# A change to a kernel

A Trainium2 kernel in raw Bass. Each change is traced through the code before it is run; then its result is given, and at the end why.

## The inputs

From the reference program:

~~~python
D_MODEL = 2048
BATCH = 1
SEQ = 256
DEPTH = 1
N_HEADS = 8
HEAD_DIM = 128
ATTN_DIM = N_HEADS * HEAD_DIM
IDX_HEADS = 16
IDX_DIM = 64
TOPK_MAX = 256
Q_BLOCK = 128
NUM_BUCKETS = 32
MAX_DISTANCE = 128
CONV_CH = 1024
CONV_WIDTH = 31
D_FF = 5632
FFN_RES_WEIGHT = 0.5
EPS = 1e-6
IN_SPLITS = (ATTN_DIM,
             ATTN_DIM,
             ATTN_DIM,
             IDX_HEADS * IDX_DIM,
             IDX_DIM,
             IDX_HEADS,
             2 * CONV_CH,
             2 * D_MODEL)
IN_DIM = int(sum(IN_SPLITS))
IN_OFFSETS = tuple(int(o) for o in np.cumsum(IN_SPLITS)[:-1])
kernel_name = "hybrid_dsa_conformer_gated_macaron"
_drawn_inputs = setup_inputs
def setup_inputs(seed: int = 0) -> dict:
    key = jax.random.key(seed)
    ks = iter(jax.random.split(key, 32))
    f32 = jnp.float32
    def w(shape, fan_in):
        return jax.random.normal(next(ks), (DEPTH,) + shape, f32) * fan_in ** -0.5
    def gain(n):
        return 1.0 + 0.05 * jax.random.normal(next(ks), (DEPTH, n), f32)
    def small(n, s=0.02):
        return s * jax.random.normal(next(ks), (DEPTH, n), f32)
    x = jax.random.normal(next(ks), (BATCH, SEQ, D_MODEL), f32)
    rel_bias = 0.5 * jax.random.normal(next(ks), (NUM_BUCKETS, N_HEADS), f32)
    return {
        "x": x,
        "rel_bias": rel_bias,
        "ffn1_pre_g": gain(D_MODEL),
        "ffn1_wg": w((D_MODEL, D_FF), D_MODEL),
        "ffn1_wu": w((D_MODEL, D_FF), D_MODEL),
        "ffn1_wd": w((D_FF, D_MODEL), D_FF),
        "ffn1_post_g": gain(D_MODEL),
        "mix_pre_g": gain(D_MODEL),
        "w_in": w((D_MODEL, IN_DIM), D_MODEL),
        "b_gate": small(2 * D_MODEL, 0.1),
        "w_o": w((ATTN_DIM, D_MODEL), ATTN_DIM),
        "conv_dw": w((CONV_WIDTH, CONV_CH), CONV_WIDTH),
        "conv_dw_b": small(CONV_CH),
        "conv_ln_g": gain(CONV_CH),
        "conv_ln_b": small(CONV_CH),
        "w_pw2": w((CONV_CH, D_MODEL), CONV_CH),
        "w_out": w((D_MODEL, D_MODEL), D_MODEL),
        "mix_post_g": gain(D_MODEL),
        "ffn2_pre_g": gain(D_MODEL),
        "ffn2_wg": w((D_MODEL, D_FF), D_MODEL),
        "ffn2_wu": w((D_MODEL, D_FF), D_MODEL),
        "ffn2_wd": w((D_FF, D_MODEL), D_FF),
        "ffn2_post_g": gain(D_MODEL),
    }
def setup_inputs(seed=0):
    import zlib
    import numpy as np
    out = dict(_drawn_inputs(seed))
    spreads = {}
    factors = {'conv_ln_b': 4.273, 'ffn2_post_g': 3.581}
    for name, (base, spread) in spreads.items():
        noise = np.random.default_rng([zlib.crc32(name.encode()), seed]).standard_normal(out[name].shape)
        drawn = base * np.exp(spread * noise) if base else spread * noise
        out[name] = __import__('jax').numpy.asarray(drawn.astype(out[name].dtype))
    for name, factor in factors.items():
        out[name] = (out[name] * factor).astype(out[name].dtype)
    return out
~~~

## The kernel

This version passes the check below. Parts that the changes do not touch are left out, as marked.

~~~python
import numpy as np
import concourse.bass as bass
from concourse import mybir
from contextlib import ExitStack
P = 128
D = 2048
SEQ = 256
TT = SEQ // P
KT = D // P
FF = 5632
FT = FF // P
CW = 512
EPS = 1e-6
HEADS, HD = 8, 128
IH, IDIM = 16, 64
CONV = 1024
CT = CONV // P
TAPS = 31
PAD = TAPS - 1
TOPK = 64
BUCKETS = 32
RING = 4
SK = 2
BLK = D // CW
KB = CW // P
NH = 2 * BLK
# ... lines 27 to 31 left out
SPAN = 2 * P + P
RELS = 3 * P - 1
Q_AT, K_AT, V_AT, QI_AT = 0, 1024, 2048, 3072
KI_AT = 4096
GLU_AT = KI_AT + IDIM + IH
GATE_AT = GLU_AT + 2 * CONV
NSMALL = IDIM + IH
UP_CHUNKS = FF // CW
UP_SLABS = 2 * KT // SK
DOWN_SLABS = FT // SK
FFN_LEFT = [2, 2]
FFN_SLABS = UP_CHUNKS * UP_SLABS + BLK * DOWN_SLABS
def mix_chunks():
    plan = [("a0", 8, 0), ("gt0", 8, 1), ("kiwi", 4, None), ("a1", 8, 0), ("gt1", 8, 1)]
    plan += [(f"qk{i}", 8, i % 2) for i in range(6)]
# ... lines 47 to 54 stand in the diff
        table[name] = (at, slabs, buf, None if buf is None else freed[buf])
        at += slabs
        if buf is not None:
            freed[buf] += 1
    return table, at, freed
MIX, MIX_END, MIX_FREED = mix_chunks()
SEVEN = (1, 3, 5, 6)
SUMMED = UP_CHUNKS - 1
DOWN_SEVEN = (9, 11, 13, 15, 17, 19)
EXTRA = (5, 7)
SEVEN_OF = (DOWN_SEVEN, DOWN_SEVEN + EXTRA)
# ... lines 66 to 70 left out
CONVERT = {0: (0,), 1: (1,), 2: (2,), 3: (3, 4), 4: (5,), 5: (6,), 6: (7,), 7: (8,), 8: (9,), 10: (10,)}
SEVENS = len(SEVEN) * SUMMED + len(SEVEN_OF[0]) + len(SEVEN_OF[1])
# ... lines 73 to 80 stand in the diff
M1, M5, M6, M7 = range(4)
C11, C21, C12, C22 = range(4)
S5, S6, S3, S7 = range(4)
Z_SUM, P_SUM, R_SUM = range(3)
def build(nc, x, rel_bias, f1_wg, f1_wu, f1_wd, f1_post, w_in, b_gate, w_o, conv_dw,
# ... lines 86 to 90 left out
    with ctx:
        at = [nc.sbuf_base + (-nc.sbuf_base) % 64]
        WORD = 2048
        def sb(name, shape, dt=f32, over=None):
            size = 4 * int(np.prod(shape[1:]))
            size += -size % 32
            off = at[0] if over is None else over
            if over is None:
                at[0] += size
            return nc.alloc_sbuf_tensor_at(name, shape, dt, offset=off), off
        ident, _ = sb("ident", [P, P])
        mean_w, _ = sb("mean_w", [P, P])
        vec, _ = sb("vec", [P, 80])
        fsq, _ = sb("fsq", [P, TT, BLK])
        stat, _ = sb("stat", [P, 56])
        minus_half, _ = sb("minus_half", [P, 1])
        at[0] += -at[0] % WORD
        wsum, _ = sb("wsum", [P, 3, CW])
        wsum_hi, _ = sb("wsum_hi", [P, 3, CW], f32r)
        res, _ = sb("res", [P, TT, D])
        act_hi, o_act = sb("act_hi", [P, NH, TT, 2, P], f32r)
        act_lo, _ = sb("act_lo", [P, NH, TT, 2, P], f32r)
        fout, _ = sb("fout", [P, NH, TT, HW], over=o_act)
        raw, _ = sb("raw", [P, RING, SK * CW])
        whi, _ = sb("whi", [P, RING, SK * CW], f32r)
        wlo, _ = sb("wlo", [P, RING, SK * CW], f32r)
# ... lines 117 to 119 left out
        h_f, _ = sb("h_f", [P, FT, SEQ], over=o_hlo)
        gpost, o_gpost = sb("gpost", [P, D])
        at[0] += 4 * CW
        nat, o_nat = sb("nat", [P, TT, CW])
        sg, o_sg = sb("sg", [P, TT, CW])
        junk, _ = sb("junk", [P, D], over=o_nat)
        bgate, o_bgate = sb("bgate", [P, 2, CW])
        assert o_bgate == o_sg + 4 * TT * CW
        comb, _ = sb("comb", [P, 4, CW], over=o_sg)
        down_wsum_lo, _ = sb("down_wsum_lo", [P, 3, CW], f32r, over=o_nat - 4 * CW)
# ... lines 130 to 132 left out
        extra_full, _ = sb("extra_full", [P, len(EXTRA), SK, SEQ], over=o_ehi)
        extra_sum, _ = sb("extra_sum", [P, len(EXTRA), 4, P], over=o_elo)
        assert o_elo + 16 * P * len(EXTRA) <= o_dsum
        down_hi, _ = sb("down_hi", [P, len(DOWN_SEVEN), 4, P], f32r, over=o_dsum)
        square_out, _ = sb("square_out", [P, TT, CW], over=o_dsum)
        o_dlo = o_dsum + 16 * P * len(DOWN_SEVEN)
        down_lo, _ = sb("down_lo", [P, len(DOWN_SEVEN), 4, P], f32r, over=o_dlo)
        down_sum, _ = sb("down_sum", [P, len(DOWN_SEVEN), 4, P], over=o_dlo)
        assert o_dlo + 16 * P * len(DOWN_SEVEN) <= o_act + 8 * KT * SEQ
        small, _ = sb("small", [P, TT, NSMALL])
        dwt, _ = sb("dwt", [P, CT, TAPS])
        assert at[0] <= nc.sbuf_usable_end, at[0]
        x_t, _ = sb("x_t", [P, NH, TT, 2, P], over=h_end - 4 * KT * SEQ)
        at[0] = o_h
        asum_hi, _ = sb("asum_hi", [P, len(SEVEN), 4, P], f32r)
        asum_lo, o_asum_lo = sb("asum_lo", [P, len(SEVEN), 4, P], f32r)
        asum, _ = sb("asum", [P, len(SEVEN), 4, P], over=o_asum_lo)
        afull, _ = sb("afull", [P, TT, 2, P])
        wsum_lo, _ = sb("wsum_lo", [P, 3, CW], f32r)
        raw_deep, _ = sb("raw_deep", [P, DEEP - RING, SK * CW])
        assert at[0] <= o_hlo, at[0]
        at[0] = o_h
        conv_in, o_cin = sb("conv_in", [P, CT, PAD + SEQ])
# ... lines 156 to 172 stand in the diff
        conv_lo, _ = sb("conv_lo", [P, CT, SEQ], f32r, over=o_cout)
        attn_hi, _ = sb("attn_hi", [P, HEADS, SEQ], f32r, over=o_qi)
# ... lines 175 to 185 stand in the diff
        chan, _ = sb("chan", [P, 2, SEQ], over=o_pt + 4 * SEQ)
        ki_pad, _ = sb("ki_pad", [P, TT, 2, P], over=o_pt)
        small_t, _ = sb("small_t", [NSMALL, SEQ], over=o_pt + 4 * TT * 2 * P)
        dw_rows, _ = sb("dw_rows", [TAPS, CONV], over=o_gconv)
        onehot, _ = sb("onehot", [BUCKETS, RELS + 1], over=o_gconv + 4096)
        relb, _ = sb("relb", [BUCKETS, HEADS], over=o_gconv + 4096 + 4 * (RELS + 1))
        banks = ctx.enter_context(nc.psum_tensor("banks", [P, 8, CW], f32))
        acc = banks[:].rearrange("p (b t) n -> p b t n", t=TT)
        msc = banks[:, 4:8, :]
        blocks = msc.rearrange("p b (c t) -> p (b c) t", t=SEQ)
# ... lines 196 to 204 left out
        def sem(name):
            return ctx.enter_context(nc.semaphore(name))
        raw_full = [sem(f"raw_full{i}") for i in range(DEEP)]
        hi_ready, lo_ready, mm_done = sem("hi_ready"), sem("lo_ready"), sem("mm_done")
        acc_free = [sem("acc_free0"), sem("acc_free1"), sem("acc_free2")]
# ... lines 210 to 218 left out
        wsum_ready, wsumhi_ready, wsumlo_ready, wsum_used = (
            sem("wsum_ready"), sem("wsumhi_ready"), sem("wsumlo_ready"), sem("wsum_used"))
        pair_added = [sem(f"pair_added{i}") for i in range(RING)]
        outer_copied, combined, silu_ready, hidden_ready = (
            sem("outer_copied"), sem("combined"), sem("silu_ready"), sem("hidden_ready"))
        outsum_ready, outhi_ready, outlo_ready, out_gained = (
            sem("outsum_ready"), sem("outhi_ready"), sem("outlo_ready"), sem("out_gained"))
# ... lines 226 to 241 left out
        dots_ready, relu_ready, score_added, score_masked, sel_ready, mask_ready = (
            sem("dots_ready"), sem("relu_ready"), sem("score_added"), sem("score_masked"),
            sem("sel_ready"), sem("mask_ready"))
        logit_psum, max_ready, exp_ready, prob_ready, pt_psum, pt_ready, pv_psum, athi_ready, atlo_ready = (
# ... lines 246 to 251 stand in the diff
            return (NH + TILED) * (p - 1) + (TILED * t + h + 1 if h < TILED else TILED + h + 1)
        def half_count(p, h, t=TT - 1):
# ... lines 254 to 259 left out
        RSTD, RPOST, TMP, MX, NMX, RSUM, RINV, MAX8 = 0, 2, 4, 8, 12, 16, 20, 32
        ffn_base = [0, MIX_END]
        freed0 = [[0, 0], MIX_FREED]
        LAST = [(FFN_SLABS, 1, BLK - 1), (MIX_END, MIX["out3"][2], BLK - 1), (MIX_END + FFN_SLABS, 1, BLK - 1)]
# ... lines 264 to 272 stand in the diff
            one(1, 1)
            with loop(1, SUMMED // 2) as k:
# ... lines 275 to 288 left out
        def loads_behind_up(f, n):
            return n // RING + 1 - UP_LOADS * (f + 1)
        w_up = [(f1_wg, f1_wu), (f2_wg, f2_wu)]
        w_down = [f1_wd, f2_wd]
        def rows(w):
            return w.rearrange("(k p) n -> p k n", p=P)
# ... lines 295 to 298 left out
        def _(sp):
            def load(j, src, slabs_done, kts=SK, width=CW, deep=False):
                if slabs_done is not None:
                    sp.wait_ge(lo_ready, slabs_done)
                dst, full = raw_slot(j, deep)
                sp.dma_start(dst[:, 0:kts * width].rearrange("p (k n) -> p k n", n=width), src).then_inc(full, 16)
# ... lines 305 to 341 left out
            def chunk(name, w, col, width=CW, kts=SK):
                n0, slabs, _, _ = MIX[name]
                for j in range(slabs):
                    load(j, rows(w)[:, j * kts:(j + 1) * kts, col:col + width], n0 + j - RING + 1, kts, width)
# ... lines 346 to 353 left out
            for i in range(2):
                chunk(f"v{i}", w_in, V_AT + i * CW)
            for i in range(BLK):
# ... lines 357 to 365 stand in the diff
            chunk("out3", w_out, (BLK - 1) * CW)
            ffn(1)
# ... lines 368 to 374 left out
        def _(pool):
# ... lines 376 to 411 left out
            for h in range(HEADS):
                pool.wait_ge(mm_done, MIX["qk0"][0] + 4 * h)
                skew = bass.AP(bias_scratch.tensor, h * RELS, [[1, P], [1, SEQ]])
# ... lines 415 to 428 stand in the diff
            def causal(t, fill_value):
                nc.gpsimd.affine_select(out=t[:, 0:SEQ], in_=t[:, 0:SEQ], compare_op=ALU.is_ge, fill=fill_value,
# ... lines 431 to 454 left out
        def _(act):
# ... lines 456 to 675 left out
            def hi_in(name, j, kts=SK, width=CW):
                n = MIX[name][0] + j
                hi(j, n - RING + 1, loads_behind_up(0, n), kts=kts, width=width)
            def span(name, a, b):
                for j in range(a, b):
                    hi_in(name, j)
            def produced(name):
                n0, slabs, buf, _ = MIX[name]
                act.wait_ge(mm_done, n0 + slabs)
                return buf
# ... lines 686 to 705 left out
            def sigmoid_gate(name, t_out):
                _, _, buf, freed = MIX[name]
                act.wait_ge(acc_free[buf], freed + 1)
                nc.scalar.activation(t_out, t_out, ACT.Sigmoid).then_inc(gate_ready, 1)
# ... lines 710 to 816 left out
            def attend(k):
                if 0 <= k - 2 < HEADS:
                    act.wait_ge(pt_psum, k - 1)
                    if k - 2 >= 2:
                        act.wait_ge(pv_psum, k - 3)
                    nc.scalar.activation(p_t[:, k % 2, :], msc[:, 2, 0:SPAN], ACT.Copy).then_inc(pt_ready, 1)
                if 0 <= k - 3 < HEADS:
                    act.wait_ge(pv_psum, k - 2)
                    nc.scalar.activation(attn_hi[:, k - 3, :], msc[:, 3, SEQ * ((k - 3) % 2):SEQ * ((k - 3) % 2) + SEQ],
                                         ACT.Copy).then_inc(athi_ready, 1)
            def exponentials(k):
                if k < HEADS:
                    lg, s = logit[k % 2], k % 2 * 2
                    act.wait_ge(max_ready, k + 1)
                    nc.scalar.activation(lg[:, 0:SEQ], lg[:, 0:SEQ], ACT.Exp, bias=stat[:, NMX + s:NMX + s + 1],
# ... lines 832 to 851 stand in the diff
                nc.scalar.activation(mix_hi[:, KB * i:KB * i + KB, :], half(i), ACT.Copy).then_inc(mixhi_ready, 1)
# ... lines 853 to 859 stand in the diff
            def out_squares(o, first):
                act.wait_ge(out_gained, o)
# ... lines 862 to 864 left out
            for q in range(KT // SK):
                seven = OUT_SUMMED + OUT_SEVEN.index(q) if q in OUT_SEVEN else None
# ... lines 867 to 888 left out
        def _(dve):
            steps = [0]
            def link(ins):
                steps[0] += 1
                ins.then_inc(dve_step, 1)
                dve.wait_ge(dve_step, steps[0])
# ... lines 895 to 1016 left out
            def ffn(f):
# ... lines 1018 to 1031 left out
                def hidden_of_first():
                    dve.wait_ge(mm_done, base + UP_SLABS)
                    dve.wait_ge(acc_free[0], freed0[f][0] + 1)
                    for t in range(TT):
                        ins = nc.vector.scalar_tensor_tensor(out=nat[:, t, :], in0=acc[:, 1, t, :], scalar=stat[:, RSTD + t:RSTD + t + 1],
                                                             in1=sg[:, t, :], op0=ALU.mult, op1=ALU.mult)
                    ins.then_inc(acc_free[1], 1)
                def hidden(c):
                    dve.wait_ge(silu_ready, SUMMED * f + c)
                    dve.wait_ge(h_psum, UP_CHUNKS * f + c)
                    for t in range(TT):
                        ins = nc.vector.scalar_tensor_tensor(out=nat[:, t, :], in0=comb[:, C12 + t, :], scalar=stat[:, RSTD + t:RSTD + t + 1],
# ... lines 1044 to 1064 left out
                def up_weight_sums(c, q, seven, opens):
# ... lines 1066 to 1068 left out
                    for n in 2 * q, 2 * q + 1:
                        slab, full = raw_slot(n, True)
                        dve.wait_ge(full, 16 * loads_in_up(f, c, n))
                        halves += slab[:, 0:CW], slab[:, CW:2 * CW]
                    b11, b21, b12q, b22 = halves
# ... lines 1074 to 1076 left out
                    sums_of_lower_rows(2 * q, True).then_inc(wsum_ready, 2)
                def weight_sums_lo(seven, low=wsum_lo):
                    dve.wait_ge(wsumhi_ready, seven + 1)
# ... lines 1080 to 1086 stand in the diff
                    dve.wait_ge(combined, combined_count(f, c, 2))
                    nc.vector.tensor_tensor(comb[:, C12:C22 + 1, :], comb[:, C12:C11:-1, :],
                                            comb[:, C22:C22 + 1, :].to_broadcast([P, 2, CW]), ALU.subtract).then_inc(combined, 2)
# ... lines 1090 to 1093 left out
                def summed(c, group):
                    first = isinstance(c, int) and c == 1
                    n0 = base + UP_SLABS * c
# ... lines 1097 to 1212 left out
            def lo_in(name, j, kts=SK, width=CW):
                lo(j, MIX[name][0] + j + 1, kts, width)
# ... lines 1215 to 1229 left out
            def produced(name):
                n0, slabs, buf, _ = MIX[name]
                dve.wait_ge(mm_done, n0 + slabs)
                return buf
# ... lines 1234 to 1245 left out
            def gate_bias(name, g, dst):
                buf = produced(name)
                dve.wait_ge(bgate_full[g % 2], 16 * (g // 2 + 1))
                for t in range(TT):
                    ins = nc.vector.scalar_tensor_tensor(out=dst[:, t, :], in0=acc[:, buf, t, :], scalar=stat[:, RSTD + t:RSTD + t + 1],
                                                         in1=bgate[:, g % 2, :], op0=ALU.mult, op1=ALU.add)
                ins.then_inc(acc_free[buf], 1)
# ... lines 1253 to 1379 left out
            nc.vector.tensor_scalar(addmask[:], addmask[:], MASKED, None, ALU.mult).then_inc(sel_ready, 1)
            dve.wait_ge(bias_full, 32 * HEADS)
            def gate_conv(i):
# ... lines 1383 to 1431 stand in the diff
                dve.wait_ge(raw_full[j % RING], 16 * loads)
                dve.wait_ge(raw_full[(j + 1) % RING], 16 * loads)
                b11, b21, b12, b22 = (raw[:, (j + u) % RING, k * CW:(k + 1) * CW] for u in range(2) for k in range(2))
                nc.vector.tensor_tensor(wsum[:, P_SUM, :], b11, b12, ALU.add).then_inc(wsum_ready, 1)
                dve.wait_ge(wsum_ready, 4 * seven + 1)
                nc.vector.tensor_tensor(wsum[:, R_SUM, :], wsum[:, P_SUM, :], b22, ALU.add).then_inc(wsum_ready, 1)
                nc.vector.tensor_tensor(b12, b12, b22, ALU.add).then_inc(wsum_ready, 1)
# ... lines 1439 to 1445 stand in the diff
                dve.wait_ge(combined, OUT_COMBINED + 2)
                nc.vector.tensor_tensor(comb[:, C12:C22 + 1, :], comb[:, C22:C22 + 1, :].to_broadcast([P, 2, CW]),
# ... lines 1448 to 1454 left out
            n0 = MIX["out1"][0]
# ... lines 1456 to 1488 left out
        def _(pe):
# ... lines 1490 to 1502 left out
            def slab(j, ready, buf, hi_, lo_, first, last, kts=SK, width=CW, opening=False):
                vh, vl = slot_view(whi, j % RING, kts, width), slot_view(wlo, j % RING, kts, width)
                for k in range(kts):
                    kt = first + k
                    o = [acc[:, buf, t, 0:width] for t in range(TT)]
                    if opening and k == 0:
                        pe.wait_ge(first_tile, 1)
                    elif k == opening:
                        pe.wait_ge(hi_ready, ready)
                    for t in range(TT):
                        mm(o[t], k_tile(hi_, kt, t), vh[:, k, :], start=kt == 0, stop=False)
                    for t in range(TT):
                        mm(o[t], k_tile(lo_, kt, t), vh[:, k, :], start=False, stop=False)
                    if k == 0:
                        pe.wait_ge(lo_ready, ready)
                    for t in range(TT):
                        ins = mm(o[t], k_tile(hi_, kt, t), vl[:, k, :], start=False, stop=kt == last)
                ins.then_inc(mm_done, 1)
# ... lines 1521 to 1529 left out
            def transposed(src, block0, tiles, a=0, b=TT, dst=blocks):
                for k in range(tiles):
                    for t in range(a, b):
                        ins = nc.tensor.transpose(dst[:, block0 + k, t * P:(t + 1) * P], src[:, t, k * P:(k + 1) * P], ident[:])
                return ins
# ... lines 1535 to 1684 left out
            def slabs(name, a, b, hi_=act_hi, lo_=act_lo, kts=SK, width=CW):
                n0, count, buf, freed = MIX[name]
                if a == 0:
                    pe.wait_ge(acc_free[buf], freed)
                def args_of(j):
                    return j, n0 + j + 1, buf, hi_, lo_, j * kts, count * kts - 1, kts, width
                ahead = RING if name == f"out{BLK - 1}" else 0
                for j in range(a, b - ahead):
                    slab(*args_of(j))
                if ahead:
                    pe.wait_ge(combined, OUT_COMBINED + 5)
                    last_slabs(2, lambda j: args_of(count - RING + j))
# ... lines 1697 to 1809 left out
            dots(15)
            slabs("gc2", 2, 8)
# ... lines 1812 to 1839 stand in the diff
                    i = OUT_SEVEN.index(q)
                    if i == 0:
                        pe.wait_ge(acc_free[0], MIX["out0"][3] + 1)
                        pe.wait_ge(acc_free[1], MIX["out3"][3])
# ... lines 1844 to 1850 stand in the diff
            pe.wait_ge(combined, OUT_COMBINED + 4)
            slabs("out3", 0, 8, mix_hi, mix_lo)
# ... lines 1853 to 1888 left out
~~~

## The check

Each version is built for the chip and then run in the instruction-level simulator with its race detector on. The run must end, and the outputs must be finite and agree with the reference within bounds. A version can fail by a data race, a semaphore race, a deadlock, NaN or inf, wrong values, a read of memory that it has not written, or a refusal by the build. The simulator fills memory that was never written with NaN and refuses most reads of bytes that still belong to an earlier tile.

## Change 1, to the kernel above

~~~diff
--- before.py
+++ after.py
@@ -47,8 +47,8 @@
     plan += [(f"v{i}", 8, i) for i in range(2)]
     plan += [(f"gc{i}", 8, i % 2) for i in range(BLK)]
     plan += [(f"pw{i}", 4, i % 2) for i in range(BLK)]
-    for i in range(BLK):
-        plan += [(f"ga{i}", 8, 0), (f"wo{i}", 4, 1)]
+    for p in range(BLK // 2):
+        plan += [(f"ga{p}", 16, None), (f"wo{2 * p}", 4, None), (f"wo{2 * p + 1}", 4, None)]
     plan += [("out0", 8, 0), ("out1", 8, None), ("out2", 8, None), ("out3", 8, 1)]
     at, freed, table = FFN_SLABS, list(FFN_LEFT), {}
     for name, slabs, buf in plan:
@@ -73,8 +73,13 @@
 ASUMS = len(SEVEN) + len(DOWN_SEVEN)
 COMBINES = SUMMED + 2
 OUT_SEVEN = (1, 3, 5, 6)
-OUT_SUMMED = SEVENS
-OUT_COMBINED = 5 * COMBINES - 1
+GATE_SEVEN = (3, 5, 6)
+GATE_PAIRS = BLK // 2
+GATE_COMBINED = 5 * COMBINES - 1
+OUT_SUMMED = SEVENS + GATE_PAIRS * len(GATE_SEVEN)
+OUT_COMBINED = GATE_COMBINED + 5 * GATE_PAIRS
+FFN_SUMMED = OUT_SUMMED + len(OUT_SEVEN)
+OUTER = COMBINES + 1 + GATE_PAIRS
 SCRATCH = 2048
 DEEP = 2 * RING
 UP_LOADS = UP_CHUNKS * UP_SLABS // DEEP
@@ -156,17 +161,17 @@
         at[0] += -at[0] % 512
         conv_out, o_cout = sb("conv_out", [P, CT, SEQ])
         qi_t, o_qi = sb("qi_t", [P, IH // 2, SEQ])
-        ki_t, _ = sb("ki_t", [P, 2, SEQ])
+        ki_t, o_ki = sb("ki_t", [P, 2, SEQ])
         q_t, o_q = sb("q_t", [P, HEADS, SEQ])
         k_t, _ = sb("k_t", [P, HEADS, SEQ])
         v_n, _ = sb("v_n", [P, TT, HEADS * HD])
-        bias, _ = sb("bias", [P, HEADS, SPAN])
+        bias, o_bias = sb("bias", [P, HEADS, SPAN])
         gconv, o_gconv = sb("gconv", [P, BLK, TT, CW])
         score, o_score = sb("score", [P, SPAN])
         work, o_work = sb("work", [P, SPAN])
         addmask, _ = sb("addmask", [P, SPAN])
         p_t, o_pt = sb("p_t", [P, 2, SPAN])
-        rel_rows, _ = sb("rel_rows", [HEADS, RELS])
+        rel_rows, o_rel = sb("rel_rows", [HEADS, RELS])
         assert at[0] <= h_end, at[0]
         squares, _ = sb("squares", [P, CT, SEQ], over=o_cin)
         conv_hi, _ = sb("conv_hi", [P, CT, SEQ], f32r, over=o_cin)
@@ -175,11 +180,20 @@
         attn_lo, _ = sb("attn_lo", [P, HEADS, SEQ], f32r, over=o_gpost)
         mix_hi, _ = sb("mix_hi", [P, KT, SEQ], f32r, over=o_q)
         mix_lo, _ = sb("mix_lo", [P, KT, SEQ], f32r, over=o_q + KT * SEQ * 4)
-        out_hi, _ = sb("out_hi", [P, len(OUT_SEVEN), 4, P], f32r, over=o_cin)
-        out_lo, o_olo = sb("out_lo", [P, len(OUT_SEVEN), 4, P], f32r, over=o_cin + 16 * P * len(OUT_SEVEN))
-        out_sum, _ = sb("out_sum", [P, len(OUT_SEVEN), 4, P], over=o_olo)
+        SUM = 16 * P
+        gsum_hi, _ = sb("gsum_hi", [P, len(GATE_SEVEN), 4, P], f32r, over=o_cin)
+        gsum_lo, o_glo = sb("gsum_lo", [P, len(GATE_SEVEN), 4, P], f32r, over=o_cin + SUM * len(GATE_SEVEN))
+        gsum, _ = sb("gsum", [P, len(GATE_SEVEN), 4, P], over=o_glo)
+        gfull, _ = sb("gfull", [P, TT, 2, P], over=o_nat)
+        gate_wsum_lo, _ = sb("gate_wsum_lo", [P, 3, CW], f32r, over=o_score)
+        assert o_score + 12 * CW <= o_rel
+        gbias = [sb("gbias0", [P, CW], over=o_nat - 4 * CW)[0], sb("gbias1", [P, CW], over=o_ki)[0]]
+        out_at = [o_glo + SUM * len(GATE_SEVEN), o_q + 2 * KT * SEQ * 4, o_cin, o_cin + 2 * SUM]
+        assert out_at[0] + 2 * SUM <= o_qi and out_at[1] + 2 * SUM <= o_bias + 4 * HEADS * SPAN
+        out_hi = [sb(f"out_hi{k}", [P, 4, P], f32r, over=a)[0] for k, a in enumerate(out_at)]
+        out_lo = [sb(f"out_lo{k}", [P, 4, P], f32r, over=a + SUM)[0] for k, a in enumerate(out_at)]
+        out_sum = [sb(f"out_sum{k}", [P, 4, P], over=a + SUM)[0] for k, a in enumerate(out_at)]
         out_wsum_lo, _ = sb("out_wsum_lo", [P, 3, CW], f32r, over=o_gconv)
-        assert o_olo + 16 * P * len(OUT_SEVEN) <= o_qi
         relu_d, _ = sb("relu_d", [P, 2, 2 * SEQ], over=o_sg)
         logit = [sb("logit0", [P, SPAN], over=o_score)[0], sb("logit1", [P, SPAN], over=o_work)[0]]
         ln_rstd, _ = sb("ln_rstd", [P, 1, SEQ], over=o_pt)
@@ -246,6 +260,9 @@
             sem("logit_psum"), sem("max_ready"), sem("exp_ready"), sem("prob_ready"), sem("pt_psum"),
             sem("pt_ready"), sem("pv_psum"), sem("athi_ready"), sem("atlo_ready"))
         bgate_full, gate_ready = [sem("bgate_full0"), sem("bgate_full1")], sem("gate_ready")
+        gsum_ready, gsumhi_ready, gsumlo_ready = sem("gsum_ready"), sem("gsumhi_ready"), sem("gsumlo_ready")
+        gbias_full = [sem("gbias_full0"), sem("gbias_full1")]
+        gate_biased, attn_gated = sem("gate_biased"), sem("attn_gated")
         mixed_ready, mixed_psum, mixhi_ready, mixlo_ready = sem("mixed_ready"), sem("mixed_psum"), sem("mixhi_ready"), sem("mixlo_ready")
         ROOT_OF_PHASE = [1, 2 + TT, 3 + 2 * TT]
         def res_count(p, h, t=TT - 1):
@@ -264,9 +281,9 @@
         LAST_ADDS = [(0, 2), (2, 4), (4, 6), (6, 7), (7, 8)]
         LEFT = [FFN_LEFT, MIX_FREED, [n + m for n, m in zip(MIX_FREED, FFN_LEFT)]]
         def seven_before(f, c, i=0):
-            return (SEVENS + len(OUT_SEVEN)) * f + len(SEVEN) * (c - 1) + i
+            return FFN_SUMMED * f + len(SEVEN) * (c - 1) + i
         def down_seven(f, half, i=0):
-            return (SEVENS + len(OUT_SEVEN)) * f + len(SEVEN) * SUMMED + len(DOWN_SEVEN) * half + i
+            return FFN_SUMMED * f + len(SEVEN) * SUMMED + len(DOWN_SEVEN) * half + i
         def combined_count(f, c, n):
             return (OUT_COMBINED + 5) * f + 5 * (c - 1) + n
         def summed_chunks(loop, one):
@@ -357,9 +374,12 @@
                 chunk(f"gc{i}", w_in, GATE_AT + D + i * CW)
             for i in range(BLK):
                 chunk(f"pw{i}", w_pw2, i * CW)
-            for i in range(BLK):
-                chunk(f"ga{i}", w_in, GATE_AT + i * CW)
-                chunk(f"wo{i}", w_o, i * CW)
+            for p in range(GATE_PAIRS):
+                for j in range(2 * KT // SK):
+                    col = GATE_AT + (2 * p + j % 2) * CW
+                    load(j, rows(w_in)[:, j // 2 * SK:j // 2 * SK + SK, col:col + CW], MIX[f"ga{p}"][0] + j - RING + 1)
+                for i in (2 * p, 2 * p + 1):
+                    chunk(f"wo{i}", w_o, i * CW)
             chunk("out0", w_out, 0)
             for j in range(2 * KT // SK):
                 load(j, rows(w_out)[:, j // 2 * SK:j // 2 * SK + SK, bass.ts(1 + j % 2, CW)], MIX["out1"][0] + j - RING + 1)
@@ -415,14 +435,16 @@
                 pool.dma_start(bias[:, h, P:SPAN], skew).then_inc(bias_full, 16)
                 skew = bass.AP(bias_scratch.tensor, h * RELS, [[1, P], [1, P]])
                 pool.dma_start(bias[:, h, 0:P], skew).then_inc(bias_full, 16)
-            gates = [f"gc{i}" for i in range(BLK)] + [f"ga{i}" for i in range(BLK)]
             def load_bgate(g):
                 col = (D if g < BLK else 0) + (g % BLK) * CW
-                if g >= 2:
-                    _, _, buf, freed = MIX[gates[g - 2]]
+                dst = bgate[:, g % 2, :] if g < BLK else gbias[g % 2][:]
+                if 2 <= g < BLK:
+                    _, _, buf, freed = MIX[f"gc{g - 2}"]
                     pool.wait_ge(acc_free[buf], freed + 1)
-                pool.dma_start(bgate[:, g % 2, :], b_gate[col:col + CW].rearrange("(o n) -> o n", o=1)
-                               .to_broadcast([P, CW])).then_inc(bgate_full[g % 2], 16)
+                elif g >= BLK + 2:
+                    pool.wait_ge(gate_biased, g - BLK - 1)
+                pool.dma_start(dst, b_gate[col:col + CW].rearrange("(o n) -> o n", o=1)
+                               .to_broadcast([P, CW])).then_inc((bgate_full if g < BLK else gbias_full)[g % 2], 16)
             load_bgate(0)
             load_bgate(1)
             load_bgate(2)
@@ -832,20 +854,21 @@
                                          accum_out=stat[:, RSUM + s:RSUM + s + 1])
                     nc.scalar.activation(lg[:, SEQ:SPAN], lg[:, SEQ:SPAN], ACT.Exp, bias=stat[:, NMX + s + 1:NMX + s + 2],
                                          accum_out=stat[:, RSUM + s + 1:RSUM + s + 2]).then_inc(exp_ready, 1)
-            for g in range(24):
-                hi_in(f"pw{g // 4}" if g < 16 else "ga0", g % 4 if g < 16 else g - 16)
+            for g in range(16):
+                hi_in(f"pw{g // 4}", g % 4)
                 if g == 5:
                     sigmoid_gate("gc3", gconv[:, 3])
                 if g % 2 == 1 and g >= 3:
                     attend((g - 3) // 2)
                 if g % 2 == 0 and g >= 4:
                     exponentials((g - 4) // 2)
-            for i in range(BLK):
-                span(f"wo{i}", 0, 4)
-                nxt = f"ga{i + 1}" if i < BLK - 1 else "out0"
-                span(nxt, 0, 2)
-                sigmoid_gate(f"ga{i}", sg[:])
-                span(nxt, 2, 8)
+            def gate_sums_hi(i):
+                act.wait_ge(gsum_ready, i + 1)
+                nc.scalar.activation(gsum_hi[:, i], gsum[:, i], ACT.Copy).then_inc(gsumhi_ready, 1)
+            def sigmoid_attn_gate(i):
+                act.wait_ge(gate_biased, i + 1)
+                nc.scalar.activation(comb[:, TT * (i % 2):TT * (i % 2) + TT, :], comb[:, TT * (i % 2):TT * (i % 2) + TT, :], ACT.Sigmoid).then_inc(gate_ready, 1)
+            def mix_split(i):
                 act.wait_ge(mixed_psum, i + 1)
                 if i == 0:
                     act.wait_ge(pv_psum, HEADS)
@@ -853,7 +876,52 @@
                 for k, q in enumerate(OUT_SEVEN):
                     if q // 2 == i:
                         act.wait_ge(outsum_ready, k + 1)
-                        nc.scalar.activation(out_hi[:, k], out_sum[:, k], ACT.Copy).then_inc(outhi_ready, 1)
+                        nc.scalar.activation(out_hi[k][:], out_sum[k][:], ACT.Copy).then_inc(outhi_ready, 1)
+            def gate_pair(p):
+                name = f"ga{p}"
+                for q in range(KT // SK):
+                    seven = OUT_SUMMED - len(GATE_SEVEN) * (GATE_PAIRS - p) + GATE_SEVEN.index(q) if q in GATE_SEVEN else None
+                    hi_in(name, 2 * q)
+                    if p == 0 and q < 2:
+                        exponentials(6 + q)
+                    if p == 0 and q == 2:
+                        gate_sums_hi(0)
+                    if p == 0 and q == 3:
+                        attend(10)
+                    if p == 0 and q == 4:
+                        gate_sums_hi(1)
+                    if q in GATE_SEVEN:
+                        act.wait_ge(wsum_ready, 4 * seven + 1)
+                    hi_in(name, 2 * q + 1)
+                    if p == 0 and q < 3:
+                        attend(7 + q)
+                    if p == 0 and q == 4:
+                        gate_sums_hi(2)
+                    if p == 1 and q == 0:
+                        mix_split(0)
+                    if p == 1 and q == 2:
+                        mix_split(1)
+                    if q in GATE_SEVEN:
+                        act.wait_ge(wsum_ready, 4 * seven + 4)
+                        act.wait_ge(wsum_used, seven)
+                        nc.scalar.activation(wsum_hi[:], wsum[:], ACT.Copy).then_inc(wsumhi_ready, 1)
+            for p in range(GATE_PAIRS):
+                gate_pair(p)
+                span(f"wo{2 * p}", 0, 2)
+                act.wait_ge(wsum_used, OUT_SUMMED - len(GATE_SEVEN) * (GATE_PAIRS - 1 - p))
+                nc.scalar.activation(comb[:, C11, :], banks[:, 4 + M1, :], ACT.Copy)
+                nc.scalar.activation(comb[:, C22, :], banks[:, 4 + M5, :], ACT.Copy).then_inc(outer_copied, 1)
+                span(f"wo{2 * p}", 2, 4)
+                span(f"wo{2 * p + 1}", 0, 1)
+                sigmoid_attn_gate(2 * p)
+                span(f"wo{2 * p + 1}", 1, 2)
+                sigmoid_attn_gate(2 * p + 1)
+                span(f"wo{2 * p + 1}", 2, 4)
+            span("out0", 0, 2)
+            mix_split(2)
+            span("out0", 2, 6)
+            mix_split(3)
+            span("out0", 6, 8)
             def hi_out(j):
                 n = MIX["out1"][0] + j
                 hi(j, n - RING + 1, loads_behind_up(0, n))
@@ -1080,7 +1148,7 @@
                     nc.vector.tensor_tensor(low[:], wsum[:], wsum_hi[:], ALU.subtract).then_inc(wsumlo_ready, 1)
                 def combine(c, group):
                     b = 4 * (1 - group)
-                    dve.wait_ge(outer_copied, (COMBINES + 1) * f + c)
+                    dve.wait_ge(outer_copied, OUTER * f + c)
                     nc.vector.tensor_tensor(comb[:, C12, :], comb[:, C11, :], banks[:, b + M6, :], ALU.add).then_inc(combined, 1)
                     dve.wait_ge(combined, combined_count(f, c, 1))
                     nc.vector.tensor_tensor(comb[:, C21, :], comb[:, C12, :], banks[:, b + M7, :], ALU.add).then_inc(combined, 1)
@@ -1383,49 +1451,152 @@
                 buf = produced(f"pw{i}")
                 dve.wait_ge(gate_ready, i + 1)
                 nc.vector.tensor_tensor(gconv[:, i], gconv[:, i], acc[:, buf], ALU.mult).then_inc(acc_free[buf], 1)
-            for g in range(24):
-                lo_in(f"pw{g // 4}" if g < 16 else "ga0", g % 4 if g < 16 else g - 16)
+            for g in range(16):
+                lo_in(f"pw{g // 4}", g % 4)
                 if g == 3:
                     gate_bias("gc3", 3, gconv[:, 3])
                     dve.wait_ge(mask_ready, 1)
-                if g % 4 == 3 and 7 <= g < 20:
+                if g % 4 == 3 and g >= 7:
                     gate_conv(g // 4 - 1)
                 if g % 2 == 1 and g >= 3:
                     attend((g - 3) // 2)
             def out_sums(k, block):
                 a11, a12, a21, a22 = (blocks[:, block + n, t * P:(t + 1) * P] for t in range(TT) for n in range(2))
-                link(nc.vector.tensor_copy(out_sum[:, k, S3, :], a21))
-                link(nc.vector.tensor_tensor(out_sum[:, k, S5, :], out_sum[:, k, S3, :], a22, ALU.subtract))
-                nc.vector.tensor_tensor(out_sum[:, k, S7, :], a11, out_sum[:, k, S3, :], ALU.subtract)
-                link(nc.vector.tensor_tensor(out_sum[:, k, S6, :], out_sum[:, k, S5, :], a11, ALU.subtract))
-                nc.vector.tensor_tensor(out_sum[:, k, S3, :], out_sum[:, k, S6, :], a12, ALU.add).then_inc(outsum_ready, 1)
-            for i in range(BLK):
-                for j in range(4):
-                    lo_in(f"wo{i}", j)
-                gate_bias(f"ga{i}", BLK + i, sg)
-                nxt = f"ga{i + 1}" if i < BLK - 1 else "out0"
-                for j in range(8):
-                    lo_in(nxt, j)
-                    if j == 3:
-                        buf = produced(f"wo{i}")
-                        dve.wait_ge(gate_ready, BLK + i + 1)
-                        nc.vector.tensor_tensor(sg[:], sg[:], acc[:, buf], ALU.mult).then_inc(acc_free[buf], 1)
-                        dve.wait_ge(acc_free[buf], MIX[f"wo{i}"][3] + 1)
-                        if i:
-                            dve.wait_ge(mixed_psum, i)
-                        nc.vector.tensor_tensor(nat[:], sg[:], gconv[:, i], ALU.add).then_inc(mixed_ready, 1)
-                    if j == 7:
-                        dve.wait_ge(mixhi_ready, i + 1)
-                        for k, q in enumerate(OUT_SEVEN):
-                            if q // 2 == i:
-                                out_sums(k, KB * (i % 2) + 2 * (q % 2))
-                        nc.vector.tensor_tensor(mix_lo[:, KB * i:KB * i + KB, :], blocks[:, KB * (i % 2):KB * (i % 2) + KB, :],
-                                                mix_hi[:, KB * i:KB * i + KB, :], ALU.subtract).then_inc(mixlo_ready, 1)
-                        for k, q in enumerate(OUT_SEVEN):
-                            if q // 2 == i:
-                                dve.wait_ge(outhi_ready, k + 1)
-                                nc.vector.tensor_tensor(out_lo[:, k], out_sum[:, k], out_hi[:, k],
-                                                        ALU.subtract).then_inc(outlo_ready, 1)
+                link(nc.vector.tensor_copy(out_sum[k][:, S3, :], a21))
+                link(nc.vector.tensor_tensor(out_sum[k][:, S5, :], out_sum[k][:, S3, :], a22, ALU.subtract))
+                nc.vector.tensor_tensor(out_sum[k][:, S7, :], a11, out_sum[k][:, S3, :], ALU.subtract)
+                link(nc.vector.tensor_tensor(out_sum[k][:, S6, :], out_sum[k][:, S5, :], a11, ALU.subtract))
+                nc.vector.tensor_tensor(out_sum[k][:, S3, :], out_sum[k][:, S6, :], a12, ALU.add).then_inc(outsum_ready, 1)
+            def gate_sums(i):
+                h = GATE_SEVEN[i]
+                if i:
+                    dve.wait_ge(gsum_ready, i)
+                link(nc.vector.tensor_tensor(gfull[:], act_hi[:, h], act_lo[:, h], ALU.add))
+                a11, a12, a21, a22 = (gfull[:, t, k, :] for t in range(TT) for k in range(2))
+                link(nc.vector.tensor_tensor(gsum[:, i, S5, :], a21, a22, ALU.subtract))
+                nc.vector.tensor_tensor(gsum[:, i, S7, :], a21, a11, ALU.subtract)
+                link(nc.vector.tensor_tensor(gsum[:, i, S6, :], gsum[:, i, S5, :], a11, ALU.subtract))
+                nc.vector.tensor_tensor(gsum[:, i, S3, :], gsum[:, i, S6, :], a12, ALU.add).then_inc(gsum_ready, 1)
+            def gate_sums_lo(i):
+                dve.wait_ge(gsumhi_ready, i + 1)
+                nc.vector.tensor_tensor(gsum_lo[:, i], gsum[:, i], gsum_hi[:, i], ALU.subtract).then_inc(gsumlo_ready, 1)
+            def gate_weight_sums(seven, loads, j):
+                dve.wait_ge(wsumlo_ready, seven)
+                dve.wait_ge(raw_full[j % RING], 16 * loads)
+                dve.wait_ge(raw_full[(j + 1) % RING], 16 * loads)
+                s = j % RING
+                b11, b12, b22 = raw[:, s, 0:CW], raw[:, s + 1, 0:CW], raw[:, s + 1, CW:2 * CW]
+                nc.vector.tensor_tensor(b12, b12, b22, ALU.add).then_inc(wsum_ready, 1)
+                dve.wait_ge(wsum_ready, 4 * seven + 1)
+                nc.vector.tensor_tensor(wsum[:, R_SUM, :], b11, b12, ALU.subtract).then_inc(wsum_ready, 1)
+                dve.wait_ge(wsum_ready, 4 * seven + 2)
+                nc.vector.tensor_tensor(wsum[:, Z_SUM:P_SUM + 1, :], wsum[:, R_SUM:R_SUM + 1, :].to_broadcast([P, 2, CW]),
+                                        raw[:, s:s + 2, CW:2 * CW], ALU.add).then_inc(wsum_ready, 2)
+            def gate_pair(p):
+                name = f"ga{p}"
+                for q in range(KT // SK):
+                    seven = OUT_SUMMED - len(GATE_SEVEN) * (GATE_PAIRS - p) + GATE_SEVEN.index(q) if q in GATE_SEVEN else None
+                    if q in GATE_SEVEN:
+                        gate_weight_sums(seven, loads_behind_up(0, MIX[name][0] + 2 * q), 2 * q)
+                    if p == 1 and q == 1:
+                        lo_in(name, 2)
+                        mixed(1)
+                        lo_in(name, 3)
+                        continue
+                    lo_in(name, 2 * q)
+                    if p == 0 and q == 1:
+                        gate_conv(3)
+                    if p == 0 and q == 2:
+                        gate_sums(1)
+                    if p == 0 and q == 3:
+                        attend(10)
+                    lo_in(name, 2 * q + 1)
+                    if p == 0 and q < 3:
+                        attend(7 + q)
+                    if p == 0 and q == 1:
+                        gate_sums(0)
+                    if p == 0 and q == 2:
+                        gate_sums_lo(0)
+                    if q in GATE_SEVEN:
+                        dve.wait_ge(wsumhi_ready, seven + 1)
+                        nc.vector.tensor_tensor(gate_wsum_lo[:], wsum[:], wsum_hi[:], ALU.subtract).then_inc(wsumlo_ready, 1)
+                    if p == 0 and q == 3:
+                        gate_sums(2)
+                    if p == 0 and q == 4:
+                        gate_sums_lo(1)
+                        gate_sums_lo(2)
+                    if p == 1 and q == 0:
+                        mix_split(0)
+                    if p == 1 and q == 2:
+                        mix_split(1)
+            def gate_combine(p):
+                dve.wait_ge(outer_copied, COMBINES + 1 + p)
+                nc.vector.tensor_tensor(comb[:, C12, :], comb[:, C11, :], banks[:, 4 + M6, :], ALU.add).then_inc(combined, 1)
+                dve.wait_ge(combined, GATE_COMBINED + 5 * p + 1)
+                nc.vector.tensor_tensor(comb[:, C21, :], comb[:, C12, :], banks[:, 4 + M7, :], ALU.add).then_inc(combined, 1)
+                dve.wait_ge(combined, GATE_COMBINED + 5 * p + 2)
+                nc.vector.tensor_tensor(comb[:, C12:C22 + 1, :], comb[:, C12:C11:-1, :],
+                                        comb[:, C22:C22 + 1, :].to_broadcast([P, 2, CW]), ALU.subtract).then_inc(combined, 2)
+            def gate_combine_last(p):
+                dve.wait_ge(mm_done, MIX[f"wo{2 * p}"][0])
+                dve.wait_ge(combined, GATE_COMBINED + 5 * p + 4)
+                nc.vector.tensor_tensor(comb[:], comb[:], banks[:, 0:4, :], ALU.add).then_inc(combined, 1)
+            def attn_gate_bias(i):
+                dve.wait_ge(combined, GATE_COMBINED + 5 * (i // 2) + 5)
+                dve.wait_ge(gbias_full[i % 2], 16 * (i // 2 + 1))
+                for t in range(TT):
+                    ins = nc.vector.scalar_tensor_tensor(out=comb[:, TT * (i % 2) + t, :], in0=comb[:, TT * (i % 2) + t, :],
+                                                         scalar=stat[:, RSTD + t:RSTD + t + 1],
+                                                         in1=gbias[i % 2][:], op0=ALU.mult, op1=ALU.add)
+                ins.then_inc(gate_biased, 1)
+            def mixed(i):
+                n0, slabs, _, _ = MIX[f"wo{i}"]
+                dve.wait_ge(mm_done, n0 + slabs)
+                dve.wait_ge(gate_ready, BLK + i + 1)
+                nc.vector.tensor_tensor(comb[:, TT * (i % 2):TT * (i % 2) + TT, :], comb[:, TT * (i % 2):TT * (i % 2) + TT, :], acc[:, 2 + i % 2], ALU.mult).then_inc(attn_gated, 1)
+                _, _, buf, freed = MIX[f"pw{i}"]
+                dve.wait_ge(acc_free[buf], freed + 1)
+                dve.wait_ge(attn_gated, i + 1)
+                if i:
+                    dve.wait_ge(mixed_psum, i)
+                nc.vector.tensor_tensor(nat[:], comb[:, TT * (i % 2):TT * (i % 2) + TT, :], gconv[:, i], ALU.add).then_inc(mixed_ready, 1)
+            def mix_split(i):
+                dve.wait_ge(mixhi_ready, i + 1)
+                for k, q in enumerate(OUT_SEVEN):
+                    if q // 2 == i:
+                        out_sums(k, KB * (i % 2) + 2 * (q % 2))
+                nc.vector.tensor_tensor(mix_lo[:, KB * i:KB * i + KB, :], blocks[:, KB * (i % 2):KB * (i % 2) + KB, :],
+                                        mix_hi[:, KB * i:KB * i + KB, :], ALU.subtract).then_inc(mixlo_ready, 1)
+                for k, q in enumerate(OUT_SEVEN):
+                    if q // 2 == i:
+                        dve.wait_ge(outhi_ready, k + 1)
+                        nc.vector.tensor_tensor(out_lo[k][:], out_sum[k][:], out_hi[k][:],
+                                                ALU.subtract).then_inc(outlo_ready, 1)
+            for p in range(GATE_PAIRS):
+                gate_pair(p)
+                first, second = f"wo{2 * p}", f"wo{2 * p + 1}"
+                for j in range(2):
+                    lo_in(first, j)
+                gate_combine(p)
+                for j in range(2, 4):
+                    lo_in(first, j)
+                gate_combine_last(p)
+                attn_gate_bias(2 * p)
+                attn_gate_bias(2 * p + 1)
+                for j in range(3):
+                    lo_in(second, j)
+                mixed(2 * p)
+                lo_in(second, 3)
+            for j in range(2):
+                lo_in("out0", j)
+            mix_split(2)
+            lo_in("out0", 2)
+            mixed(3)
+            for j in range(3, 6):
+                lo_in("out0", j)
+            mix_split(3)
+            for j in range(6, 8):
+                lo_in("out0", j)
             dve.wait_ge(gpost_full, 32)
             def out_weight_sums(seven, loads, j):
                 dve.wait_ge(wsumlo_ready, seven)
@@ -1439,7 +1610,7 @@
                 dve.wait_ge(wsum_ready, 4 * seven + 2)
                 nc.vector.tensor_tensor(wsum[:, Z_SUM, :], wsum[:, R_SUM, :], b21, ALU.add).then_inc(wsum_ready, 1)
             def out_combine():
-                dve.wait_ge(outer_copied, COMBINES + 1)
+                dve.wait_ge(outer_copied, OUTER)
                 nc.vector.tensor_tensor(comb[:, C12, :], comb[:, C11, :], banks[:, M6, :], ALU.add).then_inc(combined, 1)
                 dve.wait_ge(combined, OUT_COMBINED + 1)
                 nc.vector.tensor_tensor(comb[:, C21, :], comb[:, C12, :], banks[:, M7, :], ALU.add).then_inc(combined, 1)
@@ -1812,28 +1983,61 @@
             slabs("gc3", 0, 8)
             attend(0)
             pe.wait_ge(convlo_ready, 1)
-            for g in range(24):
-                if g < 16:
-                    slabs(f"pw{g // 4}", g % 4, g % 4 + 1, conv_hi, conv_lo)
+            for g in range(16):
+                slabs(f"pw{g // 4}", g % 4, g % 4 + 1, conv_hi, conv_lo)
+                if g % 2 == 1:
+                    attend((g + 1) // 2)
+            def gate_pair(p):
+                n0 = MIX[f"ga{p}"][0]
+                for q in range(KT // SK):
+                    if q in GATE_SEVEN:
+                        i = GATE_SEVEN.index(q)
+                        if i == 0 and p == 0:
+                            pe.wait_ge(atlo_ready, HEADS)
+                        elif i == 0:
+                            pe.wait_ge(mixlo_ready, 2)
+                        if p == 0:
+                            pe.wait_ge(gsumlo_ready, i + 1)
+                        acts = [[t[:, q, m, k, :] for t in (act_hi, act_lo)] for m, k in ((0, 0), (0, 1), (1, 1))]
+                        seven_products(OUT_SUMMED - len(GATE_SEVEN) * (GATE_PAIRS - p) + i, n0 + 2 * q + 1, 2 * q % RING, 0,
+                                       i == 0, i == len(GATE_SEVEN) - 1, acts, [gsum_hi[:, i], gsum_lo[:, i]], gate_wsum_lo)
+                    else:
+                        for j in 2 * q, 2 * q + 1:
+                            if q == 0 and p == 0:
+                                _, _, buf, freed = MIX[f"pw{2 + j}"]
+                                pe.wait_ge(acc_free[buf], freed + 1)
+                            elif j == 0:
+                                pe.wait_ge(combined, GATE_COMBINED + 5)
+                            slab(j, n0 + j + 1, j % 2, act_hi, act_lo, SK * q, KT - 1)
+                    if p == 0 and q < 2:
+                        attend(9 + q)
+                    if p == 1 and q == 0:
+                        mix_transpose(1)
+            def mix_transpose(i):
+                pe.wait_ge(mixed_ready, i + 1)
+                transposed(nat[:], KB * (i % 2), KB).then_inc(mixed_psum, 1)
+            def attn_out(i):
+                n0, count, _, _ = MIX[f"wo{i}"]
+                if i % 2 == 0:
+                    pe.wait_ge(outer_copied, COMBINES + 1 + i // 2)
                 else:
-                    slabs("ga0", g - 16, g - 15)
-                if g % 2 == 1 and g < 20:
-                    attend((g + 1) // 2)
-            pe.wait_ge(atlo_ready, HEADS)
-            for i in range(BLK):
-                slabs(f"wo{i}", 0, 4, attn_hi, attn_lo)
-                for j in range(8):
-                    if i < BLK - 1:
-                        slabs(f"ga{i + 1}", j, j + 1)
-                    else:
-                        if j == 6:
-                            pe.wait_ge(mixlo_ready, BLK)
-                        slabs("out0", j, j + 1, mix_hi, mix_lo)
-                    if j == 3:
-                        pe.wait_ge(mixed_ready, i + 1)
-                        if i >= 2:
-                            pe.wait_ge(mixlo_ready, i - 1)
-                        transposed(nat[:], KB * (i % 2), KB).then_inc(mixed_psum, 1)
+                    pe.wait_ge(combined, GATE_COMBINED + 5 * (i // 2) + 2)
+                for j in range(count):
+                    slab(j, n0 + j + 1, 2 + i % 2, attn_hi, attn_lo, SK * j, HEADS - 1)
+                    if i % 2 and j == 1:
+                        mix_transpose(i - 1)
+            for p in range(GATE_PAIRS):
+                gate_pair(p)
+                attn_out(2 * p)
+                attn_out(2 * p + 1)
+            for j in range(8):
+                if j == 0:
+                    pe.wait_ge(combined, GATE_COMBINED + 5 * GATE_PAIRS)
+                if j in (4, 6):
+                    pe.wait_ge(mixlo_ready, BLK - 1 + j // 6)
+                slabs("out0", j, j + 1, mix_hi, mix_lo)
+                if j == 1:
+                    mix_transpose(BLK - 1)
             n0 = MIX["out1"][0]
             for q in range(KT // SK):
                 if q in OUT_SEVEN:
@@ -1844,7 +2048,7 @@
                     pe.wait_ge(outlo_ready, i + 1)
                     acts = [[k_tile(t, 2 * q + k, m) for t in (mix_hi, mix_lo)] for m, k in ((0, 0), (0, 1), (1, 1))]
                     seven_products(OUT_SUMMED + i, n0 + 2 * q + 1, 2 * q % RING, 1, i == 0, i == len(OUT_SEVEN) - 1,
-                                   acts, [out_hi[:, i], out_lo[:, i]], out_wsum_lo)
+                                   acts, [out_hi[i], out_lo[i]], out_wsum_lo)
                 else:
                     for j in 2 * q, 2 * q + 1:
                         slab(j, n0 + j + 1, 2 + j % 2, mix_hi, mix_lo, SK * q, KT - 1)
~~~

### Trace

1. Hunks in order.
- `mix_chunks`: `ga0..3` (8 slabs each) become `ga0`, `ga1` (16 slabs); `ga` and `wo` lose their buffer.
- Constants: `GATE_SEVEN`, `GATE_COMBINED`, `OUT_SUMMED`, `OUT_COMBINED`, `FFN_SUMMED`, `OUTER`.
- SBUF overlays: `gsum*`, `gfull`, `gate_wsum_lo`, `gbias`, `out_hi/lo/sum` split over four places.
- Eight new semaphores; the bases in `seven_before` and `down_seven` move.
- SP: `ga` slabs alternate two column blocks.
- Pool: gate biases go to `gbias` with new waits.
- ACT, DVE, PE: gate pairs with seven products; `wo` moves to banks 4 to 7; mix transposes are re-placed.

2. Does the seven-product algebra give the gate? DVE makes b12 into T = b12+b22, then R = b11-T, Z = R+b21, P = R+b22 = b11-b12. Activations are S5 = a21-a22, S6 = S5-a11, S7 = a21-a11, S3 = S6+a12.
U2 = M1+M6 and U3 = U2+M7. Expanding, U3 = a21b11 - a22b11 + a22T; adding a22·Z gives a21b11+a22b21. U3-M5 = a21b12+a22b22. U2-M5 = a11T - S5b22; adding S3·b22 gives a11b12+a12b22.
`comb[:, C12:C11:-1, :]` reads rows 2, 1 and subtracts row 3 into rows 2, 3, which matches. Product operands sit inside `seven_products`, which is left out, but the gate's combine repeats the ffn `combine`, which takes the same group. Algebra agrees.

3. Weight slots. SP slab j holds rows `j // 2 * SK` of column block j%2, so slots 2q and 2q+1 hold (b11, b21) and (b12, b22). q=3 and q=5 give slots 2, 3; q=6 gives 0, 1. `raw[:, s:s + 2, CW:2 * CW]` is b21, b22. ACT converts slab 2q+1 only after `wsum_ready` reaches 4*seven+1, when T is in place. Increments are 1+1+2 = 4 per seven.

4. Counters. `seven` = SEVENS + 3p + i, so 0..5 after SEVENS, and OUT_SUMMED = SEVENS+6. `combined` rises 1+1+2+1 = 5 per pair; OUT_COMBINED = GATE_COMBINED+10. `outer_copied` was COMBINES before the mix; pairs make COMBINES+1 and +2; out makes COMBINES+3 = `OUTER`. The second ffn uses `OUTER * f` and `FFN_SUMMED * f`. `acc_free` loses exactly the increments of `ga` and `wo`, whose buffers are None in `freed`. `gate_ready` stays 4 + i + 1.

5. PSUM. Plain slabs write acc 0 and 1 (banks 0-3), M products banks 4-7. Attention also uses 4-7: does it finish first? PE runs `attend(10)` after q=1, and waits `atlo_ready, HEADS` before q=3.
`wo0` takes banks 4, 5 after `outer_copied`, following ACT's copies of M1 and M5. `wo1` takes 6, 7 after `combined` +2, following the M6 and M7 reads. `mix_transpose(0)` writes 4, 5 while `wo1` fills 6, 7; `mixed(0)` has read acc 2 before `mixed_ready`. `mix_transpose(1)` writes 6, 7 after `mixed(1)`.
Pair 1's sevens wait `mixlo_ready, 2`. Slabs of pair 1 wait `combined` +5, when banks 0-3 have been read. `out0` waits +10, and `mixlo_ready` 3 then 4 precedes out1's use of 4-7. The PSUM page asks for separation by bank and quadrant; each shared bank has such a wait. Whether `wsum_used` follows the last M product lies in left-out lines; GATE_SEVEN's last call passes the same flags as out's.

6. Deadlock in pair 0? PE slab 1 waits for `gate_conv(3)`, which DVE runs after slabs 0 and 1, `attend(7)` and slab 2. ACT's hi of slab 2 needs only pw3's third slab by the `n - RING + 1` argument. PE has already run `attend(8)`, and DVE `attend(7)` has the same predecessors as before. Then `attend(8)`, `gate_sums(0)`, hi 4 (needs slab 0), hi 5 (needs slab 1), ACT `attend(9)` after PE's. PE `attend(10)` gets head 7 from it. ACT `attend(10)` then follows hi 6, needing slab 2, which PE finishes before its `attend(10)`. No cycle.

7. Later waits. `mix_transpose(0)` follows wo1 slab 1 and needs DVE `mixed(0)`, after lo 2 of wo1; hi 2 needs wo0's slab 2. Free. `mix_transpose(1)` after q=0 needs `mixed(1)` after lo 2 of ga1; ACT's hi 2 follows `mix_split(0)`, which needs `mixed_psum` 1 and DVE's `out_sums`, reached after lo 1. `mix_transpose(3)` after out0 slab 1 needs `mixed(3)`, after lo 2; hi 2 follows ACT `mix_split(2)`, satisfied by `mixed_psum` 3 from wo3. Free.

8. Overlays. `gsum` starts at o_cin+6144, under `conv_hi`'s tail, with pw3 its last reader. DVE's `gate_conv(3)` calls `produced("pw3")` before `gate_sums(0)`. That closes both `gsum` and, through `gsum_ready`, `gsum_hi`.
`gate_wsum_lo` takes 6144 bytes: score, work, addmask (1536 each) and half of `p_t`. Its first write follows DVE `attend(10)`, after the last head's attention.
`out_hi[0]` spans o_cin+12288 to 16384, below o_qi at 17408. `out_hi[1]` ends at o_q+36864, exactly the end of `bias`. `out_hi[2]`, `out_hi[3]` overwrite `gsum_hi` only after `mixed_psum` 3 and 4, both issued after pair 1 on PE.

9. `comb` lies over `sg` and `bgate`. ACT writes rows 0 and 3 for pair 1 only after pair 1's `wsum_used`; PE issued `mix_transpose(1)` first, so `mixed(1)` has read rows 2, 3. `gfull` is 2048 bytes in `nat`; its three uses are separated by `gsum_ready`, and `mixed(0)` writes `nat` on DVE after `gate_sums_lo(2)`, whose wait for `gsumhi_ready` 3 follows ACT's wait for `gsum_ready` 3.

10. Biases. `gbias0` sits in the 2048-byte gap before `nat`; `gbias1` covers `ki_t` (2048 bytes). Loads 4 and 5 now have no wait of their own. Could load 5 land while PE's index dots still read `ki_t`? Load 3 waits for gc1, while `dots(15)` comes just before gc2's slab 2. The calls for loads 3 on are left out, as is their place relative to Pool's causal selects on the score; if they follow, all dots are ordered before. The printed lines show no early load, so this remains an open exposure rather than a finding. Loads 6 and 7 wait `gate_biased` 1 and 2, the last readers.

11. Legality. No GpSimd operand is in PSUM. DVE's two-input reads take at most one PSUM source: `mixed` uses `acc[:, 2 + i % 2]` with `comb`; `gate_combine_last` uses banks 0-3 with `comb`; `out_sums` first copies a21 to SBUF, so each later operation has one PSUM input.

12. No certain fault was found. The riskiest access settled by printed lines is `gate_sums(0)` over `conv_hi`, closed by `produced("pw3")` in `gate_conv(3)`. The main uncertainty is the unseen position of load 5 over `ki_t`, which would be a data race. The forecast is a pass.

Verdict before the run: it passes the check (chance of passing: 77 in 100).

### Result

The version passed the check. It also gave the right result on a Trainium2 chip.

## Why change 1 passed

A near version failed with a semaphore race:

~~~text
SemaphoreRace: DVE (I-6918) waits for semaphore $204 bgate_full1 >= 32, which can be met by Pool (I-1735) (incremented it to 32) and also by Pool (I-1744) (incremented it to 48): on hardware the wait may pass after either.
~~~

From that version to this one (the hunks that bear on the fault; 4 others are left out):

~~~diff
--- before.py
+++ after.py
@@ -263,4 +262,5 @@
         bgate_full, gate_ready = [sem("bgate_full0"), sem("bgate_full1")], sem("gate_ready")
         gsum_ready, gsumhi_ready, gsumlo_ready = sem("gsum_ready"), sem("gsumhi_ready"), sem("gsumlo_ready")
+        gbias_full = [sem("gbias_full0"), sem("gbias_full1")]
         gate_biased, attn_gated = sem("gate_biased"), sem("attn_gated")
         mixed_ready, mixed_psum, mixhi_ready, mixlo_ready = sem("mixed_ready"), sem("mixed_psum"), sem("mixhi_ready"), sem("mixlo_ready")
@@ -445,5 +445,5 @@
                     pool.wait_ge(gate_biased, g - BLK - 1)
                 pool.dma_start(dst, b_gate[col:col + CW].rearrange("(o n) -> o n", o=1)
-                               .to_broadcast([P, CW])).then_inc(bgate_full[g % 2], 16)
+                               .to_broadcast([P, CW])).then_inc((bgate_full if g < BLK else gbias_full)[g % 2], 16)
             load_bgate(0)
             load_bgate(1)
@@ -1544,7 +1544,7 @@
             def attn_gate_bias(i):
                 dve.wait_ge(combined, GATE_COMBINED + 5 * (i // 2) + 5)
-                dve.wait_ge(bgate_full[i % 2], 16 * ((BLK + i) // 2 + 1))
+                dve.wait_ge(gbias_full[i % 2], 16 * (i // 2 + 1))
                 for t in range(TT):
-                    ins = nc.vector.scalar_tensor_tensor(out=gates[:, i % 2, t, :], in0=gates[:, i % 2, t, :],
+                    ins = nc.vector.scalar_tensor_tensor(out=comb[:, TT * (i % 2) + t, :], in0=comb[:, TT * (i % 2) + t, :],
                                                          scalar=stat[:, RSTD + t:RSTD + t + 1],
                                                          in1=gbias[i % 2][:], op0=ALU.mult, op1=ALU.add)
~~~

The weak spot is the gate-bias loads. In the earlier kernel, load 5 waited for `acc_free` of `gc3`, which DVE increments after its `bgate_full1` wait. The new `load_bgate` waits only for `2 <= g < BLK` and `g >= BLK + 2`, so loads 4 and 5 wait for nothing of their own.

With one semaphore for both targets, load 5 can overlap load 3. `gate_bias("gc3", 3, ...)` waits for 16 * (3 // 2 + 1) = 32 on `bgate_full1`. The near version's message names that count, met by increments to 32 and to 48: likely loads 3 and 5.

The message shows the rule broken: for a `>=` wait that counts DMA increments, as here, an increment that the wait does not count must be ordered after the wait or after the increments that it counts. The DMA page of the Trainium skill adds that two DMAs in flight on one semaphore can fill a count before the first has landed.

The line that keeps it right is `.then_inc((bgate_full if g < BLK else gbias_full)[g % 2], 16)`, with `attn_gate_bias` waiting for `gbias_full` 16 or 32. Loads 4 and 5 bring their semaphores to 16; loads 6 and 7 wait for `gate_biased` 1 and 2, incremented after the waits for 16. The declaration of the near version's `gates` is not shown; `comb` takes 8192 bytes a partition at `o_sg`, and the change of name touches no semaphore count.

The trace in hindsight. The forecast was right. Step 10 came closest: it saw that loads 4 and 5 "now have no wait of their own" and that loads 6 and 7 follow `gate_biased`. It asked only about the bytes of `ki_t`, and no step tested which increments can meet `bgate_full1 >= 32`, the fault of the near version; the forecast of a pass was reached without weighing the `gbias_full` split.

Step 1 is false in "Eight new semaphores": there are seven, namely three `gsum` ones, two `gbias_full`, `gate_biased` and `attn_gated`. Step 8 gives `out_hi[0]` and `out_hi[1]` the bounds of each `out_hi` with its `out_lo`: `out_hi[0]` alone ends at o_cin+14336 and `out_hi[1]` at o_q+34816, and it is `out_lo[1]` that ends with `bias`.

The pass settles step 10's doubt about `ki_t` for the simulated program. The order of load 5 against the index dots, and step 5's `wsum_used`, rested on left-out lines; `o_qi at 17408` in step 8 assumed the alignment of `o_cin`.

To carry over. When a change gives later DMA loads a new destination and drops their wait, check whether they still increment the semaphore of the earlier loads, and whether a wait for an earlier count could then be met by a later load.
